# A change to a kernel

A Trainium2 kernel in Tile for eight cores. Each change is traced through the code before it is run; then its result is given, and at the end why.

## The inputs

From the reference program:

~~~python
D_MODEL = 1024
BATCH = 1
SEQ = 1024
DEPTH = 2
GRID_W = 64
Q_BLOCK = 128
HEAD_DIM = 64
EPS = 1e-6
ROPE_THETA = 10000.0
A_HEADS = 8
A_KV_HEADS = 2
A_GROUPS = A_HEADS // A_KV_HEADS
A_Q = A_HEADS * HEAD_DIM
A_KV = A_KV_HEADS * HEAD_DIM
A_OUT = A_Q
B_HEADS = 8
B_NOPE = 64
B_ROPE = 32
B_V = 64
B_Q_LORA = 256
B_KV_LORA = 128
B_OUT = B_HEADS * B_V
C_HEADS = 16
C_KV_HEADS = 4
C_GROUPS = C_HEADS // C_KV_HEADS
C_Q = C_HEADS * HEAD_DIM
C_KV = C_KV_HEADS * HEAD_DIM
WINDOW = 128
EVEN_IN = A_Q + 2 * A_KV + A_OUT + B_Q_LORA + B_KV_LORA + B_ROPE + B_OUT
EVEN_MIX = A_OUT + B_OUT
ODD_IN = C_Q + 2 * C_KV + C_Q
ODD_MIX = C_Q
N_EVEN = (DEPTH + 1) // 2
N_ODD = DEPTH // 2
kernel_name = "hybrid_gqa_mla_swa_adaln_encoder"
_drawn_inputs = setup_float32
def setup_float32(seed: int = 0) -> dict:
    key = jax.random.key(0)
    ks = jax.random.split(key, 20)
    f32 = jnp.float32
    nrm = lambda k, shape, s: jax.random.normal(k, shape, f32) * s
    gain = lambda k, shape: 1.0 + 0.02 * jax.random.normal(k, shape, f32)
    return {
        "x": nrm(ks[0], (BATCH, SEQ, D_MODEL), 1.0),
        "c": nrm(ks[1], (BATCH, D_MODEL), 1.0),
        "norm_w": gain(ks[2], (DEPTH, D_MODEL)),
        "ada_w": nrm(ks[3], (DEPTH, D_MODEL, 3 * D_MODEL), 0.02),
        "ada_b": nrm(ks[4], (DEPTH, 3 * D_MODEL), 0.02),
        "even_w_in": nrm(ks[5], (N_EVEN, D_MODEL, EVEN_IN), D_MODEL ** -0.5),
        "a_q_norm": gain(ks[6], (N_EVEN, HEAD_DIM)),
        "a_k_norm": gain(ks[7], (N_EVEN, HEAD_DIM)),
        "b_q_lora_norm": gain(ks[8], (N_EVEN, B_Q_LORA)),
        "b_kv_lora_norm": gain(ks[9], (N_EVEN, B_KV_LORA)),
        "b_w_uq": nrm(ks[10], (N_EVEN, B_Q_LORA, B_HEADS * (B_NOPE + B_ROPE)), B_Q_LORA ** -0.5),
        "b_w_uk": nrm(ks[11], (N_EVEN, B_KV_LORA, B_HEADS, B_NOPE), B_KV_LORA ** -0.5),
        "b_w_uv": nrm(ks[12], (N_EVEN, B_KV_LORA, B_HEADS, B_V), B_KV_LORA ** -0.5),
        "even_w_out": nrm(ks[13], (N_EVEN, EVEN_MIX, D_MODEL), EVEN_MIX ** -0.5),
        "odd_w_in": nrm(ks[14], (N_ODD, D_MODEL, ODD_IN), D_MODEL ** -0.5),
        "c_sink": nrm(ks[15], (N_ODD, C_HEADS), 0.5),
        "odd_w_out": nrm(ks[16], (N_ODD, ODD_MIX, D_MODEL), ODD_MIX ** -0.5),
        "final_norm": gain(ks[17], (D_MODEL,)),
    }
def setup_float32(seed=0):
    import zlib
    import numpy as np
    out = dict(_drawn_inputs(seed))
    spreads = {}
    factors = {'norm_w': 8.0,
     'ada_b': 4.305,
     'a_q_norm': 8.0,
     'a_k_norm': 8.0,
     'b_q_lora_norm': 8.0,
     'b_kv_lora_norm': 8.0,
     'b_w_uq': 3.52,
     'b_w_uk': 3.677,
     'c_sink': 8.0,
     'final_norm': 2.876}
    for name, (base, spread) in spreads.items():
        noise = np.random.default_rng([zlib.crc32(name.encode()), seed]).standard_normal(out[name].shape)
        drawn = base * np.exp(spread * noise) if base else spread * noise
        out[name] = __import__('jax').numpy.asarray(drawn.astype(out[name].dtype))
    for name, factor in factors.items():
        out[name] = (out[name] * factor).astype(out[name].dtype)
    return out
def setup_inputs():
    return {k: jnp.asarray(v).astype(jnp.bfloat16) for k, v in setup_float32(0).items()}
~~~

## The kernel

This version passes the check below. Parts that the changes do not touch are left out, as marked.

~~~python
from contextlib import ExitStack
import numpy as np
import concourse.bass as bass
from concourse import mybir
from concourse.kernels.custom_comms.operand import get_peer_info
from concourse.libnrt import PhysicalAddress, logical_to_physical_core_id
from concourse.masks import make_identity
BF = mybir.dt.bfloat16
F16 = mybir.dt.float16
F32 = mybir.dt.float32
F32R = mybir.dt.float32r
AF = mybir.ActivationFunctionType
AX = mybir.AxisListType
ALU = mybir.AluOpType
GRP = [list(range(8))]
EPS = 1e-6
NEG = -1.0e30
ALL = ("core_a", "core_b", "hbm")
def input_shard_spec():
    return {"x": (None, ALL, None), "ada_w": (None, None, ALL)}
def _tables():
    tok = np.arange(1024)
    row, col = tok // 64, tok % 64
    def cs(pos, dim):
        inv = (10000.0 ** (-np.arange(0, dim, 2, dtype=np.float32) / dim)).astype(np.float32)
        ang = pos.astype(np.float32)[:, None] * inv[None, :]
        return np.cos(ang).astype(np.float32), np.sin(ang).astype(np.float32)
    cr, sr = cs(row, 32)
    cc, sc = cs(col, 32)
# ... lines 30 to 41 left out
    dg = np.eye(128, dtype=np.float32)[:, None, :] * slopes[None, :, None]
    return rope, d, dg
def kernel(tc, ins, outs):
    nc = tc.nc
    out = outs[0]
    rope_np, d_np, dg_np = _tables()
    rope_t = nc.inline_tensor(rope_np, name="rope_tab")
    d_t = nc.inline_tensor(d_np.astype(mybir.dt.np(BF)), name="dist_tab")
    dg_t = nc.inline_tensor(dg_np.astype(mybir.dt.np(F16)), name="slope_tab")
    pid = nc.sync.partition_id()
    with ExitStack() as es:
        pool = es.enter_context(tc.tile_pool(name="sb", bufs=1))
        ps = es.enter_context(tc.tile_pool(name="ps", bufs=2, space=bass.MemoryType.PSUM))
        def T(shape, dt, name, bufs=1, tag=None):
            return pool.tile(shape, dt, name=name, bufs=bufs, tag=tag or name)
        def half():
            return ps.tile([128, 512], F32, name="half", tag="half", bufs=4)
        def ptb():
            return ps.tile([128, 1024], BF, name="ptb", tag="pt", bufs=2)
        def sm():
            return ps.tile([128, 512], F32, name="sm", tag="sm", bufs=2)
        def core(arm, rank):
            p = logical_to_physical_core_id(arm.logical - arm.logical % 8 + rank, arm.node_id_4)
            return PhysicalAddress.from_phys(p, node_id=arm.node_id_4)
        def send(cc, arm, rank, dst, src, sem):
            to = get_peer_info(arm.pa, core(arm, rank))
            cc.remote_dma(dst, src, remote_sem=sem, pid=to.peer_pid, routing_id=to.peer_routing_id,
                          dma_engine_mask=to.peer_dma_mask)
        def arrivals(arm, ranks):
            return sum(get_peer_info(core(arm, r), arm.pa).peer_dma_mask.bit_count() for r in ranks)
        def ring_exchange(win, snd):
            with tc.collective(replica_groups=GRP, shared_outs=[win[:]], sems=2, stream="ring") as cc:
                for arm in tc.SwitchCoreId([mybir.EngineType.Pool]):
                    me = arm.logical % 8
                    right, left = (me + 1) % 8, (me - 1) % 8
                    send(cc, arm, right, win[:, 0], snd[:], cc.sems[0])
                    send(cc, arm, left, win[:, 2], snd[:], cc.sems[1])
                    cc.wait_inc(cc.sems[0], arrivals(arm, [left]), acquire=[win[:]])
                    cc.wait_inc(cc.sems[1], arrivals(arm, [right]), acquire=[win[:]])
        def collect_on_0(ogt, og, yo):
            with tc.collective(replica_groups=GRP, shared_outs=[ogt[:]], sems=7, stream="out") as cc:
                for arm in tc.SwitchCoreId([mybir.EngineType.Pool]):
                    me = arm.logical % 8
                    if me:
                        for n in range(2):
                            cs_ = slice(n * 512, (n + 1) * 512)
                            send(cc, arm, 0, og[me - 1][:, cs_], yo[n][:], cc.sems[me - 1])
                    else:
                        cc.wait_entry_barrier(synchronizes=[ogt[:]])
                        for r in range(1, 8):
                            cc.wait_inc(cc.sems[r - 1], 2 * arrivals(arm, [r]), acquire=[og[r - 1]])
        def after(dmas, trig):
            dep = mybir.DependencyInfo(mybir.DependencyClass.Sync, mybir.DependencyReason.DATA)
            for d in dmas:
                tc.add_manual_dep(d.ins, trig.ins.name, dep, reason="hold bulk loads behind the exchange")
# ... lines 97 to 115 left out
        def w0load(a, b):
            return nc.sync.dma_start(out=w0[:, :, a:b], in_=w0s[:, :, a:b])
        w0load(512, 768)
        rope = T([128, 192], F32, "rope")
# ... lines 120 to 123 left out
        def load_q_side():
            w = [w0load(1280, 1696), w0load(0, 256), w0load(256, 512)]
            w.append(nc.sync.dma_start(out=wuqs[:], in_=ins["b_w_uq"][0].rearrange("(k p) (h d) -> p k h d", p=128, d=96)))
            w.append(nc.sync.dma_start(out=wuk[:], in_=ins["b_w_uk"][0].rearrange("c h d -> c (h d)")))
            return w
        wuk = T([128, 512], BF, "wuk")
        wuqs = T([128, 2, 8, 96], BF, "wuqs")
        wuq = T([128, 2, 512], BF, "wuq")
        wuv = T([128, 8, 64], BF, "wuv")
        wo0 = T([128, 8, 1024], BF, "wo0", tag="wo0")
        wo1 = T([128, 8, 1024], BF, "wo1")
        dist = T([128, 384], BF, "dist")
        def load_mid():
            w = [w0load(768, 1280), w0load(1696, 2208)]
            ada.append(T([128, 8, 384], BF, "ada1", tag="ada"))
            w.append(nc.sync.dma_start(out=ada[1][:], in_=ins["ada_w"][1].rearrange("(k p) f -> p k f", p=128)))
            w.append(nc.sync.dma_start(out=wuv[:], in_=ins["b_w_uv"][0]))
            v = ins["even_w_out"][0].rearrange("(k p) f -> p k f", p=128)
            for k in range(0, 8, 4):
                w.append(nc.sync.dma_start(out=wo0[:, k:k + 4], in_=v[:, k:k + 4]))
            return w
        def load_late():
            w = []
            w.append(nc.sync.dma_start(out=wo1[:], in_=ins["odd_w_out"][0].rearrange("(k p) f -> p k f", p=128)))
            w.append(nc.sync.dma_start(out=dist[:], in_=d_t[bass.ds(pid, 1)].rearrange("a p f -> (a p) f")))
            w.append(nc.sync.dma_start(out=sink[:], in_=ins["c_sink"][0].partition_broadcast(128)))
            w.append(nc.sync.dma_start(out=fnb[:], in_=ins["final_norm"][:].partition_broadcast(128)))
            return w
        ENG = mybir.EngineType
        ordered = ExitStack()
        ordered.enter_context(tc.manual_schedule(engines={ENG.PE, ENG.DVE, ENG.Activation, ENG.Pool}))
        idb = T([128, 128], BF, "idb")
        make_identity(nc, idb[:])
        nhalf = T([128, 8], F32, "nhalf")
        nc.gpsimd.memset(nhalf[:], -0.5)
        one32 = T([128, 128], F32, "one32")
        nc.gpsimd.memset(one32[:], 1.0)
        krp = T([128, 128], BF, "krp")
        nc.gpsimd.memset(krp[:], 0.0)
        idf = T([128, 128], F32, "idf")
        idh = T([128, 128], F16, "idh")
        ones = T([128, 2], F32R, "ones")
        def rstd(dst, ss, n):
            w = ss.shape[-1]
            t = T([128, w], F32, f"rs{n}_{w}", bufs=2)
            nc.vector.tensor_scalar(out=t[:], in0=ss, scalar1=1.0 / n, scalar2=EPS, op0=ALU.mult, op1=ALU.add)
            nc.gpsimd.tensor_tensor(out=dst, in0=t[:], in1=nhalf[:, :w], op=ALU.pow)
# ... lines 171 to 208 left out
        def ada_finish(l):
            nc.vector.tensor_tensor(out=mod[l][:], in0=modg[l][:].rearrange("p r t -> p (r t)"),
                                    in1=abT[:, 24 * l:24 * l + 24], op=ALU.add)
            nc.vector.scalar_tensor_tensor(out=sc[l][:], in0=mod[l][:, 8:16], scalar=1.0, in1=nwT[:, 8 * l:8 * l + 8],
                                           op0=ALU.add, op1=ALU.mult)
# ... lines 214 to 240 left out
        for p in range(4):
# ... lines 242 to 249 left out
            if p % 2 == 0:
                nc.vector.tensor_copy(hh[:, ks2], h32[:, ks2])
                nc.gpsimd.tensor_tensor(out=hl[:, ks2], in0=h32[:, ks2], in1=hh[:, ks2], op=ALU.subtract)
            else:
                nc.scalar.copy(hh[:, ks2], h32[:, ks2])
        for p in (1, 3):
            ks2 = slice(2 * p, 2 * p + 2)
            nc.vector.tensor_tensor(out=hl[:, ks2], in0=h32[:, ks2], in1=hh[:, ks2], op=ALU.subtract)
        def proj(dst, a, b, two):
            ks_ = [(k, h) for k in (0, 1, 4, 5, 2, 3, 6, 7) for h in ((hh, hl) if two else (hh,))]
            for i, (k, h) in enumerate(ks_):
                nc.tensor.matmul(dst, h[:, k], w0[:, k, a:b], start=i == 0, stop=i == len(ks_) - 1)
        sA = T([128, 640], BF, "sA")
        sB = T([128, 512], BF, "sB")
        gA = T([128, 8, 640], BF, "gA")
        gB = T([128, 8, 512], BF, "gB")
        pk, pva, pkv = half(), sm(), half()
        proj(pk[:, 0:128], 512, 640, True)
        proj(pva[:, 0:128], 640, 768, False)
        proj(pkv[:, 0:160], 1536, 1696, True)
        class Axial:
            def __init__(self, src, nh, c, s, name, bufs=1):
                self.src, self.nh, self.c, self.s = src, nh, c, s
                self.dst = T([128, nh, 64], F32, name + "f", bufs=bufs)
                self.t2 = T([128, nh, 64], F32, name + "t2", bufs=bufs)
            def products(self):
                nh = self.nh
                cb = self.c[:].rearrange("p (a f) -> p a f", a=1).broadcast_to([128, nh, 64])
                nc.vector.tensor_tensor(out=self.dst[:], in0=self.src.rearrange("p (h f) -> p h f", f=64), in1=cb, op=ALU.mult)
                s5 = self.src.rearrange("p (h r s e) -> p h r s e", r=2, s=2, e=16)
                t5 = self.t2[:].rearrange("p h (r s e) -> p h r s e", r=2, s=2)
                sb5 = self.s[:].rearrange("p (a r s e) -> p a r s e", a=1, r=2, s=2).broadcast_to([128, nh, 2, 2, 16])
                for j in range(2):
                    nc.vector.tensor_tensor(out=t5[:, :, :, j], in0=s5[:, :, :, 1 - j], in1=sb5[:, :, :, j], op=ALU.mult)
            def add(self):
                nc.vector.tensor_tensor(out=self.dst[:], in0=self.dst[:], in1=self.t2[:], op=ALU.add)
            def scale(self, r):
                rb = r.rearrange("p (h a) -> p h a", a=1).broadcast_to([128, self.nh, 64])
                nc.vector.tensor_tensor(out=self.dst[:], in0=self.dst[:], in1=rb, op=ALU.mult)
        def rope32(dst, src, nh, name):
            t2 = T([128, nh, 32], F32, name + "t2")
            ctb = rope[:, 128:160].rearrange("p (a f) -> p a f", a=1).broadcast_to([128, nh, 32])
            stb = rope[:, 160:192].rearrange("p (a f) -> p a f", a=1).broadcast_to([128, nh, 32])
            nc.vector.tensor_tensor(out=dst[:], in0=src, in1=ctb, op=ALU.mult)
            for j in range(2):
                nc.vector.tensor_tensor(out=t2[:, :, j * 16:(j + 1) * 16], in0=src[:, :, (1 - j) * 16:(2 - j) * 16],
                                        in1=stb[:, :, j * 16:(j + 1) * 16], op=ALU.mult)
            nc.vector.tensor_tensor(out=dst[:], in0=dst[:], in1=t2[:], op=ALU.add)
# ... lines 298 to 311 left out
        nc.scalar.activation(sA[:, 512:640].bitcast(F16), pva[:, 0:128], AF.Copy, scale=0.5)
        nc.scalar.copy(kp[:, 0:2, 64:128], kf[:])
        nc.scalar.copy(kp[:, 2:4, 64:128], kp[:, 2:4, 0:64])
        jk = T([128, 128], F32, "jk")
        sskv = T([128, 1], F32, "sskv")
        nc.scalar.activation(jk[:], pkv[:, 0:128], AF.Square, accum_out=sskv[:])
        pkT = ptb()
        for j in range(4):
            nc.tensor.transpose(pkT[:, j * 128:(j + 1) * 128], kp[:, j], idb[:])
        rkv = T([128, 1], F32, "rkv")
        rstd(rkv[:], sskv[:], 128)
        kr = T([128, 1, 32], F32, "kr")
        rope32(kr, pkv[:, 128:160].rearrange("p (a f) -> p a f", a=1), 1, "kr")
        nc.scalar.copy(sA[:, 256:512], pkT[:, 256:512])
        nc.vector.tensor_copy(sA[:, 0:256], pkT[:, 0:256])
        nc.vector.tensor_copy(krp[:, 0:32], kr[:, 0])
        nc.vector.tensor_tensor(out=krp[:, 64:96], in0=kr[:, 0], in1=krp[:, 0:32], op=ALU.subtract)
        nc.scalar.copy(krp[:, 32:64], kr[:, 0])
        kvn = T([128, 128], F32, "kvn")
        nc.vector.scalar_tensor_tensor(out=kvn[:], in0=pkv[:, 0:128], scalar=rkv[:], in1=gkv[:], op0=ALU.mult, op1=ALU.mult)
        qc, qs = gain_tabs(gq, "gq_", 0.125)
        pq = [None, None]
        pq[0] = half()
        proj(pq[0][:, 0:256], 0, 256, True)
        pkvT = sm()
        nc.tensor.transpose(pkvT[:, 0:128], kvn[:], idf[:])
        pkrT = ptb()
        nc.tensor.transpose(pkrT[:, 0:128], krp[:], idb[:])
        nc.scalar.copy(sB[:, 384:512].bitcast(F16), kvn[:])
        nc.scalar.copy(sB[:, 0:128], pkvT[:, 0:128])
        nc.vector.tensor_copy(sB[:, 256:384], pkrT[:, 0:128])
        nc.vector.tensor_tensor(out=sB[:, 128:256], in0=pkvT[:, 0:128], in1=sB[:, 0:128], op=ALU.subtract)
        with tc.collective(replica_groups=GRP, shared_outs=[gA[:], gB[:]], sems=2, stream="kv") as cc:
            incA = cc.remote_dma_broadcast_einops(gA[:], sA[:], remote_sem=cc.sems[0], repeat="R p f -> S p R f")
            incB = cc.remote_dma_broadcast_einops(gB[:], sB[:], remote_sem=cc.sems[1], repeat="R p f -> S p R f")
            trig_kv = cc.last_trigger
            cc.wait_inc(cc.sems[0], incA, acquire=[gA[:]])
            cc.wait_inc(cc.sems[1], incB, acquire=[gB[:]])
        after(load_mid(), trig_kv)
        gbc = {}
        def gate_row(l, tag, eng):
            gd = nc.dram_tensor(f"gate_row{l}", [8, 128], F32)
            pgr = sm()
            nc.tensor.transpose(pgr[0:8, 0:128], mod[l][:, 16:24], idf[:])
            grow = T([8, 128], F32, f"grow{l}")
            nc.vector.tensor_copy(grow[:], pgr[0:8, 0:128])
            eng.dma_start(out=gd[:, :], in_=grow[:])
            gbc[l] = T([128, 1024], F32, f"gbc{l}", tag=tag)
            return eng.dma_start(out=gbc[l][:], in_=gd[:, :].flatten().partition_broadcast(128))
        qT = T([128, 8, 128], BF, "qT")
        qps = {}
        def q_chain(g):
            src = pq[g][:, 0:256]
            sqq = T([128, 4, 64], F32, "sqq", bufs=2, tag="silu_t")
            nc.scalar.activation(sqq[:], src.rearrange("p (h f) -> p h f", f=64), AF.Square)
            ax = Axial(src, 4, qc, qs, "q", bufs=2)
            ssq = T([128, 4], F32, "ssq", bufs=2)
            rq = T([128, 4], F32, "rq", bufs=2)
            nc.vector.tensor_reduce(out=ssq[:], in_=sqq[:], op=ALU.add, axis=AX.X)
            rstd(rq[:], ssq[:], 64)
            ax.products()
            ax.add()
            ax.scale(rq[:])
            qp = qps[g] = T([128, 4, 2, 64], BF, "qp", bufs=2)
            nc.scalar.copy(qp[:, :, 0], ax.dst[:])
            nc.vector.tensor_tensor(out=qp[:, :, 1], in0=ax.dst[:], in1=qp[:, :, 0], op=ALU.subtract)
        def q_T(g):
            pqT = ptb()
            for h in range(4):
                nc.tensor.transpose(pqT[:, h * 128:(h + 1) * 128], qps[g][:, h].rearrange("p a f -> p (a f)"), idb[:])
            nc.scalar.copy(qT[:, 4 * g:4 * g + 4], pqT[:, 0:512].rearrange("p (h t) -> p h t", h=4))
        q_chain(0)
        pcq = half()
        proj(pcq[:, 0:256], 1280, 1536, True)
        gate_row(0, "fa", nc.sync)
        nc.gpsimd.tensor_copy(wuq[:].rearrange("p k (h d) -> p k h d", d=64), wuqs[:, :, :, 0:64])
        qrp = T([128, 8, 128], BF, "qrp")
        nc.gpsimd.memset(qrp[:, :, 96:128], 0.0)
        q_T(0)
        pq[1] = sm()
        proj(pq[1][:, 0:256], 256, 512, True)
        cqh = T([128, 2, 128], BF, "cqh")
        cql = T([128, 2, 128], BF, "cql")
        wukT = T([128, 4, 128], BF, "wukT")
        qnh = T([128, 4, 128], BF, "qnh")
        qnl = T([128, 4, 128], BF, "qnl")
        qlh = T([128, 8, 128], BF, "qlh")
        qll = T([128, 8, 128], BF, "qll")
        qrT = T([128, 8, 128], BF, "qrT")
        cqn = T([128, 256], F32, "cqn")
        def cq_norm():
            jq = T([128, 256], F32, "jq")
            sscq = T([128, 1], F32, "sscq")
            nc.scalar.activation(jq[:], pcq[:, 0:256], AF.Square, accum_out=sscq[:])
            rcq = T([128, 1], F32, "rcq")
            rstd(rcq[:], sscq[:], 256)
            nc.vector.tensor_scalar(out=cqn[:], in0=pcq[:, 0:256], scalar1=rcq[:], scalar2=96.0 ** -0.5,
                                    op0=ALU.mult, op1=ALU.mult)
        def cq_T():
            pcT = sm()
            for k in range(2):
                nc.tensor.transpose(pcT[:, k * 128:(k + 1) * 128], cqn[:, k * 128:(k + 1) * 128], idf[:])
            for k in range(2):
                nc.scalar.activation(cqh[:, k], pcT[:, k * 128:(k + 1) * 128], AF.Copy, scale=glT[:, k:k + 1])
                nc.vector.scalar_tensor_tensor(out=cql[:, k], in0=pcT[:, k * 128:(k + 1) * 128], scalar=glT[:, k:k + 1],
                                               in1=cqh[:, k], op0=ALU.mult, op1=ALU.subtract)
        def uk_T():
            pwk = ptb()
            for j in range(4):
                nc.tensor.transpose(pwk[:, j * 128:(j + 1) * 128], wuk[:, j * 128:(j + 1) * 128], idb[:])
            nc.scalar.copy(wukT[:], pwk[:, 0:512].rearrange("p (j c) -> p j c", j=4))
        cqs = [(k, cx) for k in range(2) for cx in (cqh, cql)]
        def q_nope():
            pqn = sm()
            for j in range(4):
                for i, (k, cx) in enumerate(cqs):
                    nc.tensor.matmul(pqn[:, j * 128:(j + 1) * 128], wuq[:, k, j * 128:(j + 1) * 128], cx[:, k],
                                     start=i == 0, stop=i == 3)
            pqn3 = pqn[:].rearrange("p (j t) -> p j t", j=4)
            nc.scalar.copy(qnh[:], pqn3)
            nc.vector.tensor_tensor(out=qnl[:], in0=pqn3, in1=qnh[:], op=ALU.subtract)
        def q_rope():
            pqr = sm()
            for i, (k, cx) in enumerate(cqs):
                nc.tensor.matmul(pqr[:, 0:256], cx[:, k], wuqs[:, k, :, 64:96], start=i == 0, stop=i == 3)
            qr = T([128, 8, 32], F32, "qr")
            rope32(qr, pqr[:, 0:256].rearrange("p (h f) -> p h f", f=32), 8, "qr")
            nc.vector.tensor_copy(qrp[:, :, 0:32], qr[:])
            nc.gpsimd.tensor_copy(qrp[:, :, 64:96], qr[:])
            nc.vector.tensor_tensor(out=qrp[:, :, 32:64], in0=qr[:], in1=qrp[:, :, 0:32], op=ALU.subtract)
        def slot(h):
            return (h % 2) * 4 + h // 2
        def q_lat(e):
            pql = sm()
            r = slice(64 * e, 64 * e + 64)
            for j in range(4):
                for x, qn in enumerate((qnh, qnl)):
                    nc.tensor.matmul(pql[:, j * 128:(j + 1) * 128], wukT[r, j], qn[r, j], start=x == 0, stop=x == 1)
            pql3 = pql[:].rearrange("p (h t) -> p h t", h=4)
            nc.scalar.copy(qlh[:, 4 * e:4 * e + 4], pql3)
            nc.vector.tensor_tensor(out=qll[:, 4 * e:4 * e + 4], in0=pql3, in1=qlh[:, 4 * e:4 * e + 4], op=ALU.subtract)
        def qr_T():
            pqrT = ptb()
            for h in range(8):
                nc.tensor.transpose(pqrT[:, h * 128:(h + 1) * 128], qrp[:, h], idb[:])
            pq3 = pqrT[:].rearrange("p (h t) -> p h t", h=8)
            nc.scalar.copy(qrT[:, 0:4], pq3[:, 0:4])
            nc.vector.tensor_copy(qrT[:, 4:8], pq3[:, 4:8])
        def silu2(dst, src, name):
            t = T([128, 512], F32, "silu_t", bufs=2)
            nc.scalar.activation(t[:], src, AF.Tanh, scale=0.5)
            nc.vector.scalar_tensor_tensor(out=dst, in0=t[:], scalar=1.0, in1=src, op0=ALU.add, op1=ALU.mult)
        gate0 = T([128, 2, 512], F16, "gate0")
        def gate_proj(j):
            a = (768, 1696)[j]
            pg = sm()
            proj(pg[:], a, a + 512, False)
            silu2(gate0[:, j], pg[:], f"g{j}")
        def load_w1(row1):
            w1 = T([128, 8, 2560], BF, "w1", tag="w")
            w1s = ins["odd_w_in"][0].rearrange("(k p) f -> p k f", p=128)
            for a, b in ((1024, 1536), (0, 1024), (1536, 2560)):
                after([nc.sync.dma_start(out=w1[:, :, a:b], in_=w1s[:, :, a:b])], row1)
            return w1
        raw = T([128, 1024], F16, "raw")
        mix = T([128, 1024], F16, "mix")
# ... lines 478 to 485 left out
        def scores(i):
            pS = [half(), half()]
            P = Ps[i] = T([128, 1024], BF, "P", bufs=3)
            h = i % 8
            for n in range(2):
                o = pS[n][:]
                ks_ = slice(4 * n, 4 * n + 4)
                if i < 8:
                    g = h // 4
                    terms = [(qT[:, h], gA[:, ks_, (2 * x + g) * 128:(2 * x + g + 1) * 128]) for x in range(2)]
                else:
                    terms = [(qlh[:, slot(h)], gB[:, ks_, 0:128]), (qlh[:, slot(h)], gB[:, ks_, 128:256]),
                             (qll[:, slot(h)], gB[:, ks_, 0:128]), (qrT[:, h], gB[:, ks_, 256:384])]
                for t, (l_, r_) in enumerate(terms):
                    nc.tensor.matmul(o, l_, r_, start=t == 0, stop=t == len(terms) - 1)
                nc.vector.tensor_reduce(out=nm2[:, i, n:n + 1], in_=o, op=ALU.max, axis=AX.X, negate=True)
            nc.vector.tensor_tensor(out=nmx[:, i:i + 1], in0=nm2[:, i, 0:1], in1=nm2[:, i, 1:2], op=ALU.min)
            for n in range(2):
                cs_ = slice(n * 512, (n + 1) * 512)
                nc.scalar.activation(P[:, cs_], pS[n][:], AF.Exp, bias=nmx[:, i:i + 1], accum_out=sums[:, i, n:n + 1])
        def probs_T(i):
            pT = ptb()
            P = Ps.pop(i)
            PT = PTs[i] = T([128, 8, 128], BF, "PT", bufs=3)
            for k in range(8):
                nc.tensor.transpose(pT[:, k * 128:(k + 1) * 128], P[:, k * 128:(k + 1) * 128], idb[:])
            nc.vector.tensor_copy(PT[:, 0:4], pT[:, 0:512].rearrange("p (k t) -> p k t", k=4))
            nc.scalar.copy(PT[:, 4:8], pT[:, 512:1024].rearrange("p (k t) -> p k t", k=4))
        def values(i):
            PT = PTs.pop(i)
            h = i % 8
            nc.vector.tensor_tensor(out=den[:, i:i + 1], in0=sums[:, i, 0:1], in1=sums[:, i, 1:2], op=ALU.add)
            nc.vector.reciprocal(out=rec[:, i:i + 1], in_=den[:, i:i + 1])
            pO = pOs[i] = sm()
            if i < 8:
                g = h // 4
                for k in range(8):
                    nc.tensor.matmul(pO[:, 0:64], PT[:, k], gA[:, k, 512 + 64 * g:576 + 64 * g].bitcast(F16), start=k == 0, stop=k == 7)
                finish_head(i)
            else:
                for k in range(8):
                    nc.tensor.matmul(pO[:, 0:128], gB[:, k, 384:512].bitcast(F16), PT[:, k], start=k == 0, stop=k == 7)
                ol = T([128, 128], F16, "ol", bufs=2)
                nc.scalar.activation(ol[:], pO[:, 0:128], AF.Copy, scale=1.0 / 32)
                pOs[i] = (pO, ol)
        def finish_head(i):
            h = i % 8
            if i < 8:
                src = pOs.pop(i)[:, 0:64]
            else:
                pO, ol = pOs.pop(i)
                src = pO[:, 128:192]
                nc.tensor.matmul(src, ol[:], wuv[:, h], start=True, stop=True)
            nc.vector.tensor_scalar_mul(raw[:, i * 64:(i + 1) * 64], src, rec[:, i:i + 1])
        def gating(f):
            fs = slice(f * 128, (f + 1) * 128)
            eng = nc.vector if f == 7 else nc.gpsimd
            eng.tensor_tensor(out=mix[:, fs], in0=raw[:, fs], in1=gate0[:].rearrange("p a f -> p (a f)")[:, fs], op=ALU.mult)
        def ptb16():
            return ps.tile([128, 1024], F16, name="ptb16", tag="pt", bufs=2)
        def mix_chunk(m, mt, f, eng):
            pm = ptb16()
            nc.tensor.transpose(pm[:, 0:128], m[:, f * 128:(f + 1) * 128], idh[:])
            eng(mt[:, f], pm[:, 0:128])
        py = None
        wo0h, wo1h = wo0[:].bitcast(F16), wo1[:].bitcast(F16)
        def out0(f, n, last):
            for d in range(4 * n, 4 * n + 4):
                nc.tensor.matmul(py[n][:, d % 4 * 128:(d % 4 + 1) * 128], wo0h[:, f, d * 128:(d + 1) * 128], mT[:, f],
                                 start=False, stop=last, skip_group_check=True)
        def fold_pieces():
            for l, (w, wh) in enumerate(((wo0, wo0h), (wo1, wo1h))):
                for f in range(8):
                    for n in range(2):
                        cs_ = slice(n * 512, (n + 1) * 512)
                        nc.gpsimd.tensor_tensor(out=wh[:, f, cs_], in0=w[:, f, cs_], in1=gbc[l][:, cs_], op=ALU.mult)
                        yield
        folds = fold_pieces()
        def fold(n):
            for _ in range(n):
                next(folds, None)
        w1 = None
        dg = None
        def mod1_start():
            after(load_late(), ada_start(1))
        def mod1_finish():
            nonlocal w1, dg
            ada_finish(1)
            w1 = load_w1(gate_row(1, "fb", nc.sync))
            dg = T([128, 16, 128], F16, "dg", tag="hx")
            nc.sync.dma_start(out=dg[:], in_=dg_t[:, :, :])
        extras = {
            0: (lambda: q_chain(1), cq_norm),
            1: (lambda: q_T(1), cq_T, uk_T),
            2: (q_nope, q_rope),
            3: (lambda: q_lat(0), lambda: q_lat(1), qr_T),
            4: (lambda: gate_proj(0), lambda: nc.gpsimd.tensor_scalar_mul(wuv[:], wuv[:], 16.0)),
            6: (lambda: gate_proj(1), mod1_start),
            9: (mod1_finish,),
        }
        if True:
            done, queued, gated, chunks, chunks_ = set(), [], [], [], []
            N = len(order)
            scores(order[0])
            for t in range(N + 3):
                if t + 1 < N:
                    scores(order[t + 1])
                for piece in extras.get(t, ()):
                    piece()
                for f in chunks_:
                    mix_chunk(mix, mT, f, nc.scalar.copy)
                    queued.append(f)
                chunks_, chunks = chunks, []
                if t < N:
                    probs_T(order[t])
                if 0 <= t - 1 < N:
                    values(order[t - 1])
                    if order[t - 1] < 8:
                        done.add(order[t - 1])
                if 0 <= t - 2 < N and order[t - 2] >= 8:
                    finish_head(order[t - 2])
                    done.add(order[t - 2])
                if t == N:
                    py = [half(), half()]
                    for d in range(8):
                        nc.tensor.matmul(py[d // 4][:, d % 4 * 128:(d % 4 + 1) * 128], xb[:, d * 128:(d + 1) * 128], idb[:],
                                         start=d % 4 == 0, stop=False, skip_group_check=True)
                    early = list(queued)
                    for f in early:
                        for n in range(2):
                            out0(f, n, False)
                for f in range(8):
                    if t >= (6 if f < 4 else 8) and {2 * f, 2 * f + 1} <= done and f not in gated:
                        gating(f)
                        gated.append(f)
                        chunks.append(f)
                fold(0 if t < 7 else 2)
            for f in chunks_ + chunks:
                mix_chunk(mix, mT, f, nc.scalar.copy)
                queued.append(f)
            assert len(queued) == 8
            rest = queued[len(early):]
            x1T = T([128, 8, 128], F32, "x1T", tag="fa")
            sq1 = T([128, 8, 128], F32R, "sq1", tag="fc")
            u1 = T([128, 8, 128], F32, "u1", tag="fb")
            h1 = T([128, 8, 128], F16, "h1")
            pss = sm()
            for n in range(2):
                for f in rest:
                    out0(f, n, f == rest[-1])
                py4 = py[n][:].rearrange("p (k t) -> p k t", k=4)
                nc.scalar.activation(sq1[:, 4 * n:4 * n + 4], py4, AF.Square)
            for d in range(4):
                nc.vector.tensor_scalar_mul(u1[:, d], py[0][:, d * 128:(d + 1) * 128], sc[1][:, d:d + 1])
            for d in range(8):
                nc.tensor.matmul(pss[:, 0:2], sq1[:, d], ones[:, 0:2], start=d == 0, stop=d == 7)
            r1c = T([128, 1], F32, "r1c")
            rstd(r1c[:], pss[:, 0:1], 1024)
            for d in range(4, 8):
                nc.scalar.activation(u1[:, d], py[1][:, d % 4 * 128:(d % 4 + 1) * 128], AF.Copy, scale=sc[1][:, d:d + 1])
            dr1 = T([128, 128], F32, "dr1")
            nc.vector.tensor_scalar_mul(dr1[:], idf[:], r1c[:])
            nc.tensor.matmul(pss[:, 128:256], one32[:], dr1[:], start=True, stop=True)
            hn = T([128, 8, 128], F32, "hn", tag="fc")
            for n in range(4):
                ds_ = slice(2 * n, 2 * n + 2)
                r1b = pss[:, 128:256].rearrange("p (a t) -> p a t", a=1).broadcast_to([128, 2, 128])
                nc.vector.tensor_tensor(out=hn[:, ds_], in0=u1[:, ds_], in1=r1b, op=ALU.mult)
                nc.scalar.activation(h1[:, 2 * n], hn[:, 2 * n], AF.Identity, bias=mod[1][:, 2 * n:2 * n + 1])
                nc.vector.tensor_scalar_add(h1[:, 2 * n + 1], hn[:, 2 * n + 1], mod[1][:, 2 * n + 1:2 * n + 2])
            nc.scalar.copy(x1T[:, 0:4], py[0][:].rearrange("p (k t) -> p k t", k=4))
            nc.scalar.copy(x1T[:, 4:8], py[1][:].rearrange("p (k t) -> p k t", k=4))
        ordered.close()
        win = T([128, 3, 512], F16, "win")
        pk1 = sm()
        for j in range(2):
            for d in range(8):
                nc.tensor.matmul(pk1[:, j * 128:(j + 1) * 128], w1[:, d, 1024 + j * 128:1024 + (j + 1) * 128], h1[:, d],
                                 start=d == 0, stop=d == 7)
        for d in range(8):
            nc.tensor.matmul(pk1[:, 256:512], h1[:, d], w1[:, d, 1280:1536], start=d == 0, stop=d == 7)
        snd = T([128, 512], F16, "snd")
        nc.vector.tensor_copy(snd[:, 0:256], pk1[:, 0:256])
        nc.scalar.activation(snd[:, 256:512], pk1[:, 256:512], AF.Copy, scale=0.5)
        nc.gpsimd.tensor_copy(win[:, 1], snd[:])
        ring_exchange(win, snd)
        fold(32)
        q1 = T([128, 16, 128], F16, "q1", tag="ada")
        nc.gpsimd.memset(q1[:], 0.0)
        for j in range(8):
            pq1 = sm()
            for d in range(8):
                nc.tensor.matmul(pq1[:, 0:128], w1[:, d, j * 128:(j + 1) * 128], h1[:, d], start=d == 0, stop=d == 7)
            r = slice(64 * ((j // 2) % 2), 64 * ((j // 2) % 2) + 64)
            nc.scalar.activation(q1[r, 2 * j], pq1[0:64, 0:128], AF.Copy, scale=0.125)
            nc.vector.tensor_scalar_mul(q1[r, 2 * j + 1], pq1[64:128, 0:128], 0.125)
        gate1 = T([128, 2, 512], F16, "gate1")
        for j in range(2):
            pg = sm()
            for d in range(8):
                nc.tensor.matmul(pg[:], h1[:, d], w1[:, d, 1536 + j * 512:2048 + j * 512], start=d == 0, stop=d == 7)
            silu2(gate1[:, j], pg[:], f"gc{j}")
# ... lines 688 to 694 left out
        def scores1(j):
            pS = [half(), half()]
            P1 = P1s[j] = T([128, 2, 385], BF, "P1", bufs=3, tag="P")
            gg = j // 4
            for e in range(2):
                h = 2 * j + e
                o = pS[e][:, 0:384]
                nc.tensor.matmul(o, dg[:, h], dist[:], start=True, stop=False)
                nc.tensor.matmul(o, q1[:, h], win[:, :, gg * 128:(gg + 1) * 128], start=False, stop=True)
                nc.tensor.matmul(pS[e][:, 384:385], idb[:], sink[:, h:h + 1], start=True, stop=True,
                                 skip_group_check=True)
                nc.vector.tensor_reduce(out=nm1[:, h:h + 1], in_=pS[e][:, 0:385], op=ALU.max, axis=AX.X, negate=True)
            for e in range(2):
                h = 2 * j + e
                nc.scalar.activation(P1[:, e], pS[e][:, 0:385], AF.Exp, bias=nm1[:, h:h + 1], accum_out=sum1[:, h:h + 1])
        def probs1_T(j):
            pT = ptb()
            P1 = P1s.pop(j)
            for e in range(2):
                for b in range(3):
                    nc.tensor.transpose(pT[:, (3 * e + b) * 128:(3 * e + b + 1) * 128], P1[:, e, b * 128:(b + 1) * 128], idb[:])
            PT1 = PT1s[j] = T([128, 6, 128], BF, "PT1", bufs=3, tag="PT")
            nc.vector.tensor_copy(PT1[:, 0:4], pT[:, 0:512].rearrange("p (k t) -> p k t", k=4))
            nc.scalar.copy(PT1[:, 4:6], pT[:, 512:768].rearrange("p (k t) -> p k t", k=2))
        def values1(j):
            PT1 = PT1s.pop(j)
            hs = slice(2 * j, 2 * j + 2)
            nc.vector.reciprocal(out=rec1[:, hs], in_=sum1[:, hs])
            pO = sm()
            for e in range(2):
                g = j // 2
                for b in range(3):
                    nc.tensor.matmul(pO[:, e * 64:(e + 1) * 64], PT1[:, 3 * e + b], win[:, b, 256 + g * 64:320 + g * 64],
                                     start=b == 0, stop=b == 2)
            js = slice(j * 128, (j + 1) * 128)
            rb = rec1[:, hs].rearrange("p (e a) -> p e a", a=1).broadcast_to([128, 2, 64])
            nc.vector.tensor_tensor(out=raw1[:, js].rearrange("p (e f) -> p e f", e=2),
                                    in0=pO[:, 0:128].rearrange("p (e f) -> p e f", e=2), in1=rb, op=ALU.mult)
            eng = nc.vector if j == 7 else nc.gpsimd
            eng.tensor_tensor(out=mix1[:, js], in0=raw1[:, js], in1=gate1[:].rearrange("p a f -> p (a f)")[:, js], op=ALU.mult)
        ogt = T([128, 7, 1024], BF, "og", tag="wo0")
        og = [ogt[:, r] for r in range(7)]
        x2 = T([128, 1024], BF, "x2j", tag="junk")
        ss2 = T([128, 2], F32, "ss2")
        with tc.manual_schedule(engines={ENG.PE, ENG.DVE, ENG.Activation}):
            scores1(0)
            py1 = None
            for t in range(11):
                if t + 1 < 8:
                    scores1(t + 1)
                if t < 8:
                    probs1_T(t)
                if 3 <= t:
                    mix_chunk(mix1, mT1, t - 3, nc.scalar.copy)
                if 1 <= t < 9:
                    values1(t - 1)
                if t == 8:
                    py1 = [half(), half()]
                    for d in range(8):
                        nc.tensor.matmul(py1[d // 4][:, d % 4 * 128:(d % 4 + 1) * 128], x1T[:, d], idf[:], start=d % 4 == 0, stop=False,
                                         skip_group_check=True)
                    for f in range(5):
                        for n in range(2):
                            cs_ = slice(n * 512, (n + 1) * 512)
                            nc.tensor.matmul(py1[n][:], mT1[:, f], wo1h[:, f, cs_], start=False, stop=False, skip_group_check=True)
            for n in range(2):
                cs_ = slice(n * 512, (n + 1) * 512)
                for f in (5, 6, 7):
                    nc.tensor.matmul(py1[n][:], mT1[:, f], wo1h[:, f, cs_], start=False, stop=f == 7, skip_group_check=True)
                nc.scalar.activation(x2[:, cs_], py1[n][:], AF.Square, accum_out=ss2[:, n:n + 1])
            sst = T([128, 1], F32, "sst")
            nc.vector.tensor_tensor(out=sst[:], in0=ss2[:, 0:1], in1=ss2[:, 1:2], op=ALU.add)
# ... lines 767 to 780 left out
~~~

## The check

Each version is built for the chip and then run in the instruction-level simulator with its race detector on. The run must end, and the outputs must be finite and agree with the reference within bounds. A version can fail by a data race, a semaphore race, a deadlock, NaN or inf, wrong values, a read of memory that it has not written, or a refusal by the build. The simulator fills memory that was never written with NaN and refuses most reads of bytes that still belong to an earlier tile. Tile gives a tile its slot at its first write; tiles of one tag take their slots in the order in which the code first writes them, while other ready work may be reordered; a deadlock over slots is found when the kernel is built. The race detector takes semaphore waits and drains, with what follows from them, as order. Queue order serves between TensorE's matmuls and transposes, except in the row-tile case below; on another engine it does not order a compute instruction's write after an earlier compute instruction's read, whatever the distance. It also counts as data races, when nothing orders them, two engines on one PSUM bank and 32-partition quadrant, reads included; two matmuls from different row tiles of one tiling mode into one bank and quadrant; and two Pool instructions in which different Q7 cores both read or both write the same 16 partitions, the cores being counted from each operand's start partition. A wait on an engine's compute instruction covers its earlier compute instructions. Most reads of SBUF or PSUM bytes last written under another tensor's name are refused, padding included.

## Change 1, to the kernel above

~~~diff
--- before.py
+++ after.py
@@ -58,6 +58,8 @@
             return ps.tile([128, 512], F32, name="half", tag="half", bufs=4)
         def ptb():
             return ps.tile([128, 1024], BF, name="ptb", tag="pt", bufs=2)
+        def ptf():
+            return ps.tile([128, 512], F32, name="ptf", tag="pt", bufs=2)
         def sm():
             return ps.tile([128, 512], F32, name="sm", tag="sm", bufs=2)
         def core(arm, rank):
@@ -351,7 +353,7 @@
         gbc = {}
         def gate_row(l, tag, eng):
             gd = nc.dram_tensor(f"gate_row{l}", [8, 128], F32)
-            pgr = sm()
+            pgr = ptf()
             nc.tensor.transpose(pgr[0:8, 0:128], mod[l][:, 16:24], idf[:])
             grow = T([8, 128], F32, f"grow{l}")
             nc.vector.tensor_copy(grow[:], pgr[0:8, 0:128])
@@ -360,16 +362,20 @@
             return eng.dma_start(out=gbc[l][:], in_=gd[:, :].flatten().partition_broadcast(128))
         qT = T([128, 8, 128], BF, "qT")
         qps = {}
-        def q_chain(g):
+        axs = {}
+        def q_chain_a(g):
             src = pq[g][:, 0:256]
             sqq = T([128, 4, 64], F32, "sqq", bufs=2, tag="silu_t")
             nc.scalar.activation(sqq[:], src.rearrange("p (h f) -> p h f", f=64), AF.Square)
             ax = Axial(src, 4, qc, qs, "q", bufs=2)
             ssq = T([128, 4], F32, "ssq", bufs=2)
             rq = T([128, 4], F32, "rq", bufs=2)
+            axs[g] = (ax, rq)
             nc.vector.tensor_reduce(out=ssq[:], in_=sqq[:], op=ALU.add, axis=AX.X)
             rstd(rq[:], ssq[:], 64)
             ax.products()
+        def q_chain_b(g):
+            ax, rq = axs[g]
             ax.add()
             ax.scale(rq[:])
             qp = qps[g] = T([128, 4, 2, 64], BF, "qp", bufs=2)
@@ -380,19 +386,26 @@
             for h in range(4):
                 nc.tensor.transpose(pqT[:, h * 128:(h + 1) * 128], qps[g][:, h].rearrange("p a f -> p (a f)"), idb[:])
             nc.scalar.copy(qT[:, 4 * g:4 * g + 4], pqT[:, 0:512].rearrange("p (h t) -> p h t", h=4))
-        q_chain(0)
-        pcq = half()
+        wukT = T([128, 4, 128], BF, "wukT")
+        def uk_T():
+            pwk = ptb()
+            for j in range(4):
+                nc.tensor.transpose(pwk[:, j * 128:(j + 1) * 128], wuk[:, j * 128:(j + 1) * 128], idb[:])
+            nc.scalar.copy(wukT[:], pwk[:, 0:512].rearrange("p (j c) -> p j c", j=4))
+        q_chain_a(0)
+        pcq = sm()
         proj(pcq[:, 0:256], 1280, 1536, True)
+        q_chain_b(0)
+        pq[1] = sm()
+        proj(pq[1][:, 0:256], 256, 512, True)
+        q_T(0)
+        uk_T()
         gate_row(0, "fa", nc.sync)
         nc.gpsimd.tensor_copy(wuq[:].rearrange("p k (h d) -> p k h d", d=64), wuqs[:, :, :, 0:64])
         qrp = T([128, 8, 128], BF, "qrp")
         nc.gpsimd.memset(qrp[:, :, 96:128], 0.0)
-        q_T(0)
-        pq[1] = sm()
-        proj(pq[1][:, 0:256], 256, 512, True)
         cqh = T([128, 2, 128], BF, "cqh")
         cql = T([128, 2, 128], BF, "cql")
-        wukT = T([128, 4, 128], BF, "wukT")
         qnh = T([128, 4, 128], BF, "qnh")
         qnl = T([128, 4, 128], BF, "qnl")
         qlh = T([128, 8, 128], BF, "qlh")
@@ -408,18 +421,13 @@
             nc.vector.tensor_scalar(out=cqn[:], in0=pcq[:, 0:256], scalar1=rcq[:], scalar2=96.0 ** -0.5,
                                     op0=ALU.mult, op1=ALU.mult)
         def cq_T():
-            pcT = sm()
+            pcT = ptf()
             for k in range(2):
                 nc.tensor.transpose(pcT[:, k * 128:(k + 1) * 128], cqn[:, k * 128:(k + 1) * 128], idf[:])
             for k in range(2):
                 nc.scalar.activation(cqh[:, k], pcT[:, k * 128:(k + 1) * 128], AF.Copy, scale=glT[:, k:k + 1])
                 nc.vector.scalar_tensor_tensor(out=cql[:, k], in0=pcT[:, k * 128:(k + 1) * 128], scalar=glT[:, k:k + 1],
                                                in1=cqh[:, k], op0=ALU.mult, op1=ALU.subtract)
-        def uk_T():
-            pwk = ptb()
-            for j in range(4):
-                nc.tensor.transpose(pwk[:, j * 128:(j + 1) * 128], wuk[:, j * 128:(j + 1) * 128], idb[:])
-            nc.scalar.copy(wukT[:], pwk[:, 0:512].rearrange("p (j c) -> p j c", j=4))
         cqs = [(k, cx) for k in range(2) for cx in (cqh, cql)]
         def q_nope():
             pqn = sm()
@@ -575,23 +583,27 @@
             dg = T([128, 16, 128], F16, "dg", tag="hx")
             nc.sync.dma_start(out=dg[:], in_=dg_t[:, :, :])
         extras = {
-            0: (lambda: q_chain(1), cq_norm),
-            1: (lambda: q_T(1), cq_T, uk_T),
-            2: (q_nope, q_rope),
-            3: (lambda: q_lat(0), lambda: q_lat(1), qr_T),
-            4: (lambda: gate_proj(0), lambda: nc.gpsimd.tensor_scalar_mul(wuv[:], wuv[:], 16.0)),
-            6: (lambda: gate_proj(1), mod1_start),
+            0: (lambda: q_T(1), q_nope),
+            1: (q_rope,),
+            2: (lambda: q_lat(0),),
+            3: (lambda: q_lat(1),),
+            4: (qr_T,),
+            6: (lambda: gate_proj(0), lambda: nc.gpsimd.tensor_scalar_mul(wuv[:], wuv[:], 16.0)),
+            7: (mod1_start,),
+            8: (lambda: gate_proj(1),),
             9: (mod1_finish,),
         }
         if True:
             done, queued, gated, chunks, chunks_ = set(), [], [], [], []
             N = len(order)
+            q_chain_a(1)
+            cq_norm()
             scores(order[0])
+            q_chain_b(1)
+            cq_T()
             for t in range(N + 3):
                 if t + 1 < N:
                     scores(order[t + 1])
-                for piece in extras.get(t, ()):
-                    piece()
                 for f in chunks_:
                     mix_chunk(mix, mT, f, nc.scalar.copy)
                     queued.append(f)
@@ -605,6 +617,8 @@
                 if 0 <= t - 2 < N and order[t - 2] >= 8:
                     finish_head(order[t - 2])
                     done.add(order[t - 2])
+                for piece in extras.get(t, ()):
+                    piece()
                 if t == N:
                     py = [half(), half()]
                     for d in range(8):
@@ -615,11 +629,12 @@
                         for n in range(2):
                             out0(f, n, False)
                 for f in range(8):
-                    if t >= (6 if f < 4 else 8) and {2 * f, 2 * f + 1} <= done and f not in gated:
+                    if t >= (7 if f < 4 else 9) and {2 * f, 2 * f + 1} <= done and f not in gated:
                         gating(f)
                         gated.append(f)
                         chunks.append(f)
-                fold(0 if t < 7 else 2)
+                if 7 <= t < 15:
+                    fold(2)
             for f in chunks_ + chunks:
                 mix_chunk(mix, mT, f, nc.scalar.copy)
                 queued.append(f)
@@ -669,7 +684,7 @@
         nc.scalar.activation(snd[:, 256:512], pk1[:, 256:512], AF.Copy, scale=0.5)
         nc.gpsimd.tensor_copy(win[:, 1], snd[:])
         ring_exchange(win, snd)
-        fold(32)
+        fold(10)
         q1 = T([128, 16, 128], F16, "q1", tag="ada")
         nc.gpsimd.memset(q1[:], 0.0)
         for j in range(8):
@@ -736,7 +751,7 @@
         og = [ogt[:, r] for r in range(7)]
         x2 = T([128, 1024], BF, "x2j", tag="junk")
         ss2 = T([128, 2], F32, "ss2")
-        with tc.manual_schedule(engines={ENG.PE, ENG.DVE, ENG.Activation}):
+        with tc.manual_schedule(engines={ENG.PE, ENG.DVE, ENG.Activation, ENG.Pool}):
             scores1(0)
             py1 = None
             for t in range(11):
@@ -748,6 +763,7 @@
                     mix_chunk(mix1, mT1, t - 3, nc.scalar.copy)
                 if 1 <= t < 9:
                     values1(t - 1)
+                fold(1)
                 if t == 8:
                     py1 = [half(), half()]
                     for d in range(8):
~~~

### Trace

1. The hunks, in order.
   - New `ptf()`: F32 [128,512], one 2 KiB bank, in tag "pt" (bufs=2).
   - `pgr` moves from "sm" to "pt".
   - `q_chain` is split into `q_chain_a` and `q_chain_b`, with `axs` carrying `ax` and `rq`.
   - `uk_T` and `wukT` move up; `pcq` moves from "half" to "sm"; `q_T(0)` and the projection for `pq[1]` are reordered.
   - `pcT` moves to "pt".
   - `extras` is re-timed. `q_chain_a(1)` and `cq_norm` go before `scores(order[0])`, `q_chain_b(1)` and `cq_T` after it.
   - Extras run after `finish_head`; gating starts at 7 and 9 at the earliest, instead of 6 and 8.
   - `fold(2)` runs only for 7 <= t < 15; `fold(32)` becomes `fold(10)`; the second manual schedule gains Pool and a `fold(1)` on each trip.

2. `ptf`. The bf16 [128,1024] tile of `ptb` is 2 KiB per partition and so is F32 [128,512], so the tag's slots stay one bank each. `mod[l]`, `cqn` and `idf` are F32 in an F32 transpose output. PSUM totals stay at 4 + 2 + 2 = 8 banks.

3. Slots of "sm" in the printed lines before the loop: `pva`, `pkvT`, `pcq`, `pq[1]`. `pcq` takes the slot of `pva`, whose printed reader is the scaled copy into `sA`. `pq[1]` takes the slot of `pkvT`, read into `sB` earlier. Next is `pqn` at t = 0. It needs `pcq` or `pq[1]` released; the readers of `pcq` are the square and the `tensor_scalar` in `cq_norm`, both issued before `scores(order[0])`. No cycle arises there.

4. Slots of "pt": `pqT`(0), `pwk`, `pgr`, `pcT`, then `pT` and `pqT`(1). Each is copied out right after its transposes, before the second following tile of the tag. `wuk` and `wuqs` are loaded by `load_q_side`, whose call is left out. `uk_T` precedes `gate_row(0, ...)` on PE; nothing printed makes `wuk` depend on that row.

5. `q_chain_b(1)` reads `axs[1]`, set by `q_chain_a(1)`. `dst`, `t2`, `ssq` and `rq` have two buffers each, so group 1 does not disturb group 0. `qT[:, 4:8]` is written at t = 0 after `scores(order[1])`; the earlier code wrote it at t = 1 after `scores(order[2])`, so it is available sooner.

6. Does a score read `qrT` before its write? `qr_T` now runs at t = 4 after `scores(order[5])`, where the earlier code ran it at t = 3 after `scores(order[4])`. `order` is in a left-out part. If `order[5]` is 8 or more, the read comes first; the printed lines do not settle it. `q_lat(0)` and `q_lat(1)` at 2 and 3 precede it.

7. The `wuv` scaling moves to t = 6, after `finish_head(order[4])`. A latent head among `order[0..4]` would meet the unscaled `wuv`, which again depends on `order`. Gating for f < 4 begins at t = 7, after `gate_proj(0)` at 6; f >= 4 begins at 9 at the earliest, after `gate_proj(1)` at 8. Those close.

8. Fold counts. `fold_pieces` yields 2 × 8 × 2 = 32 pieces, 16 for `wo0`, then 16 for `wo1`. The loop gives 8 trips × 2 = 16, t = 7 to 14, exactly `wo0`. With N = 16 (heads 0 to 15), `out0` first reads `wo0h` at t = 16, after its folds. `fold(10)` covers `wo1` f = 0 to 4. The second loop's first six trips, t = 0 to 5, cover f = 5, 6, 7; trips 6 to 10 find the generator empty. The matmuls at t = 8 read f = 0 to 4 and the last ones 5 to 7. Every weight is folded before use in code order, so values are right if the kernel can be scheduled.

9. Slots under the folds. The pieces for l = 1 read `gbc[1]`, made by `gate_row(1, "fb", nc.sync)`: `T([128, 1024], F32, f"gbc{l}", tag=tag)` with bufs=1. Then `u1 = T([128, 8, 128], F32, "u1", tag="fb")` uses the same one slot. `gbc[1]` is first written at t = 9 and `u1` after the head loop. So `u1`'s first write must wait until every access to `gbc[1]` is over. Can all sixteen `wo1` pieces run before `u1`?

10. In the earlier code 12 trips × 2 = 24 pieces ran in the first region. The other 8 came from `fold(32)`, outside any manual schedule. Though written after `u1`, they need only `wo1` and `gbc[1]`, so Pool could take them as other ready work before the `win` copy, which depends on `u1`. That freed the slot.

11. After the change, the ten pieces of `fold(10)` are still in the free stretch and can run early in the same way. The last six are inside `manual_schedule(engines={..., ENG.Pool})`. There Pool keeps the written order. At t = 0 Pool issues `fold(1)`; at t = 1 it issues first, from `values1(0)`, `eng.tensor_tensor(out=mix1[:, js], in0=raw1[:, js], ...)` with `eng = nc.gpsimd` because j = 0, and only then `fold(1)`.

12. Following that product back: `raw1` needs `pO` and `rec1`, which need `scores1(0)`, which reads `q1` and `win`. Those come from `pk1` and `pq1`, matmuls on `h1`; `h1` comes from `hn`, and `hn` from `u1`. So the fold piece of t = 1 stands behind an instruction that needs `u1`, while `u1`'s slot needs that piece to finish, since it reads `gbc[1]`. Pieces of t = 2 to 5 stand behind further such products. The loop closes: `u1` write → release of `gbc[1]` → fold at t = 1 → `mix1` of j = 0 → `scores1(0)` → `h1` → `u1`.

13. Could another slot break it? "fb" is requested with bufs=1 at both printed places. Could the piece use different bytes? `in1=gbc[l][:, cs_]` names that tile. The other pair, `gbc[0]` with `x1T` on "fa", is safe because its last reader is the piece at t = 14. Nothing printed frees the "fb" slot earlier.

14. Weighing. The ordering doubts of steps 6 and 7 hang on an unseen list. The cycle of step 12 is fixed by printed tags and by Pool's newly manual order, on every schedule, and is met when slots are assigned at build. The forecast is a deadlock over the slot of tag "fb".

Verdict before the run: it deadlocks (chance of passing: 4 in 100).

### Result

The version deadlocked.

~~~text
concourse.bass_interp.DeadlockException: Deadlock detected!
Tile u1_1407 (needed by I-1428, InstTensorScalarPtr from kernel.py::654) is waiting for a slot of tag 'fb' of pool 'sb' (bufs=1); all of that tag's slots are held by gbc1_1051.
If the tiles on a line above must be live at the same time, raise bufs= for their tag or give some of them another tag.
Core 0, ins I-1429, InstTensorScalarPtr from kernel.py::654 deadlocked waiting for instruction I-1428, InstTensorScalarPtr from kernel.py::654 to start in instruction I-1429
Core 0, ins I-1430, InstTensorScalarPtr from kernel.py::654 deadlocked waiting for instruction I-1428, InstTensorScalarPtr from kernel.py::654 to start in instruction I-1430
Core 0, ins I-1442, InstTensorScalarPtr from kernel.py::171 deadlocked waiting for instruction I-1431, InstTensorScalarPtr from kernel.py::654 to start in instruction I-1442
Core 0, ins I-1443, InstTensorTensor from kernel.py::172 deadlocked waiting for instruction I-1442, InstTensorScalarPtr from kernel.py::171 to complete in instruction I-1443
Core 0, ins I-1445, InstActivation from kernel.py::660 deadlocked waiting for instruction I-1444, InstActivation from kernel.py::660 to start in instruction I-1445
Core 0, ins I-1446, InstActivation from /opt
~~~

## Trying a fix

Step 12 found this cycle. The message's u1_1407, first written by I-1428, wants the single buffer of tag 'fb' that gbc1_1051 holds for folds now behind Pool's `mix1` products. The repair must separate the two; tag "ada" adds no space and keeps the interleaved folds.

~~~diff
--- before.py
+++ after.py
@@ -643,5 +643,5 @@
             x1T = T([128, 8, 128], F32, "x1T", tag="fa")
             sq1 = T([128, 8, 128], F32R, "sq1", tag="fc")
-            u1 = T([128, 8, 128], F32, "u1", tag="fb")
+            u1 = T([128, 8, 128], F32, "u1", tag="ada")
             h1 = T([128, 8, 128], F16, "h1")
             pss = sm()
~~~

`u1` takes 4 KiB of the 6 KiB slot of `ada1`, likely last read in `ada_start(1)`, which `sc[1]` needs anyway. `q1` follows once `hn` has read `u1`, before anything in the second loop, so no cycle returns there. Space stays level. The main risk is hidden: if `order[5]` is a latent head, its scores read `qrT` before `qr_T` at t = 4. Left-out users of "ada" are a lesser risk. Passing is likelier than not. Chance of passing: 72 in 100.

The patched version passed the check.

The run confirms that with `u1` under "ada" the kernel builds and passes; it was not run on a chip. The patch cures the fault for the check and gives up only some freedom: the `memset` of `q1` now waits for the reads of `u1`. "The repair must separate the two" is too strong: the six late pieces could also return to the free stretch. The last use of `ada1` was a guess at left-out lines.

## Why change 1 failed

The deciding rule is Tile's: a shared slot passes on only when its earlier tile has no use left. It applies here to the bufs=1 slot that `gate_row(1, "fb", nc.sync)` and `u1` share. Before the change, the pieces written after `u1` stood outside any manual schedule, so Pool could take them early. After it, the last six pieces stand in Pool's manual order, five of them behind `mix1` products that need `u1`. The message names the slot and its holder; the Pool part of the loop is read from the code.

On a chip. The build stops while the instructions are being ordered, so no program exists and nothing reaches a chip.

The trace in hindsight. The forecast was right, with the right cause. Steps 9 to 12 decided it: the "fb" slot in step 9, the protection in the earlier code in step 10, and the closed loop in steps 11 and 12. The counts of steps 8 and 10 hold when recounted.

Steps 6 and 7 rested on the left-out `order`. The patched version passes with those lines untouched, so on the simulator `qrT` and `wuv` are in time.

To carry over. When uses of a tile are moved later into a region whose engine order is fixed, find the tile that takes its slot next and check that no instruction ahead of those uses in that order depends on it.
